# A change to a kernel

A Trainium2 kernel in Tile. Each change is traced through the code before it is run; then its result is given, and at the end why.

## The inputs

From the reference program:

~~~python
D_MODEL = 1024
BATCH = 1
SEQ = 256
DEPTH = 2
PLE_DIM = 256
D_FF = 2816
D_RNN = D_MODEL
RNN_BLOCKS = 16
RNN_BW = D_RNN // RNN_BLOCKS
CONV_W = 4
RG_C = 8.0
N_HEADS = 8
HEAD_DIM = 128
D_ATTN = N_HEADS * HEAD_DIM
Q_BLOCK = 128
N_IN = 2 * D_RNN + 3 * D_ATTN + N_HEADS + 2 * D_MODEL
EPS = 1e-6
GRID_W = 64
CTX_LEN = 256
A_HEADS = 4
A_KV_HEADS = 2
B_HEADS = 4
B_KV_HEADS = 2
Q_WIDTH = (A_HEADS + B_HEADS) * HEAD_DIM
KV_WIDTH = 2 * (A_KV_HEADS + B_KV_HEADS) * HEAD_DIM
BLOCK = 128
WINDOW = 128
ROPE_THETA = 10000.0
FNET_GROUPS = 4
CONV_W_2 = 3
N_MOD = 6
N_ATTN_LAYERS = (DEPTH + 1) // 2
N_FOURIER_LAYERS = DEPTH // 2
F32 = jnp.float32
_drawn_inputs = setup_inputs
def setup_inputs(seed=0):
    out = dict(first_inputs(seed))
    for name, value in second_inputs(seed + 1).items():
        if name != "x":
            out[name + "_2"] = value
    return out
def setup_inputs(seed=0):
    import zlib
    import numpy as np
    out = dict(_drawn_inputs(seed))
    spreads = {}
    factors = {'merge_b': 8.0,
     'rg_ba': 8.0,
     'rg_bx': 8.0,
     'q_norm': 6.101,
     'k_norm': 6.807,
     'ple_norm': 4.831,
     'ple_b_gate': 8.0,
     'norm_g_2': 3.253,
     'q_norm_g_2': 8.0,
     'k_norm_g_2': 8.0,
     'sink_2': 64.0,
     'ffn_conv_b_2': 5.802}
    for name, (base, spread) in spreads.items():
        noise = np.random.default_rng([zlib.crc32(name.encode()), seed]).standard_normal(out[name].shape)
        drawn = base * np.exp(spread * noise) if base else spread * noise
        out[name] = __import__('jax').numpy.asarray(drawn.astype(out[name].dtype))
    for name, factor in factors.items():
        out[name] = (out[name] * factor).astype(out[name].dtype)
    return out
~~~

## The kernel

This version passes the check below. Parts that the changes do not touch are left out, as marked.

~~~python
import math
from contextlib import ExitStack
import numpy as np
import concourse.bass as bass
import concourse.tile as tile
from concourse import mybir
from concourse.masks import make_identity
F32 = mybir.dt.float32
F32R = mybir.dt.float32r
I32 = mybir.dt.int32
AF = mybir.ActivationFunctionType
ALU = mybir.AluOpType
PSUM = bass.MemoryType.PSUM
P = 128
S = 256
D = 1024
DFF = 2816
NH = 8
HD = 128
CTX = 256
EPS = 1e-6
BIG = 3.0e38
N_UNITS = 610
N_MOD_UNITS = 224
ROWS = ["ffn1_norm", "mix_norm", "ffn2_norm", "ple_norm", "ple_b_gate"]
ROW_FINAL = 10
SLOTS = {"a": 22, "r": 9, "y": 8, "g": 4, "t": 4, "row": 4, "bg": 2, "bg2": 2, "xn": 4}
BANKS = {"ps": 3, "acc": 4, "bg": 1}
UNIT = 1024
N_W, N_SPLIT = 3, 5
TAIL = 4
C_MB, C_CW, C_CB, C_BA, C_BX, C_LAM, C_FB, C_QG, C_KG = 0, 16, 48, 56, 64, 72, 80, 81, 82
C_L1 = 83
C_FCW, C_FCB = 2 * C_L1, 2 * C_L1 + 132
C_L2 = 176
C_C = 2 * C_L1 + 2 * C_L2
C_CC = C_C + 8
N_COLS = C_CC + 8
class Kernel:
    def __init__(self, tc, A, out):
        self.tc, self.nc, self.A, self.out = tc, tc.nc, A, out
        self.specs, self.mod_specs = [], []
        self.uid = 0
    def nm(self, s):
        self.uid += 1
        return f"{s}_{self.uid}"
    def t(self, tag, shape, dt=F32, bufs=1):
        return self.pool.tile(shape, dt, tag=tag, name=self.nm(tag), bufs=bufs)
    def m2(self, tag, dt=F32):
        return self.t(tag, [P, 512], dt, SLOTS[tag])
    def sm(self, n, dt=F32):
        return self.t("sm" + self.stream, [P, 16], dt, 12)[:, :n]
    def ps(self, tag="ps"):
        return self.psp.tile([P, 512], F32, tag=tag, name=self.nm(tag), bufs=BANKS[tag])
    def raw_unit(self, spec):
        i = len(self.specs)
        self.specs.append(spec)
        w = self.t("w", [P, UNIT], F32, N_W)
        self.nc.sync.dma_start(w, self.A["W"][i])
        return w
    def split(self, w):
        wh = self.t("wh", [P, UNIT], F32R, N_SPLIT)
        self.nc.scalar.copy(wh, w)
        wl = self.t("wl", [P, UNIT], F32R, N_SPLIT)
        self.nc.vector.tensor_tensor(wl, w, wh.bitcast(F32), ALU.subtract)
        return wh, wl
    def unit(self, name, layer, r0, nk, c0, ncol):
        wh, wl = self.split(self.raw_unit((name, layer, r0, nk, c0, ncol)))
        return (
            wh.rearrange("p (k c) -> p k c", k=nk),
            wl.rearrange("p (k c) -> p k c", k=nk),
        )
    def units_a(self, name, layer, c0):
        return [self.unit(name, layer, 256 * j, 2, c0, 512) for j in range(4)]
    def units_b(self, name, layer, c0):
        return [self.unit(name, layer, 0, 8, c0 + P * j, P) for j in range(2)]
    def unit_c(self, name, layer, kc):
        wh, wl = self.unit(name, layer, P * kc, 1, 0, D)
        return wh[:, 0], wl[:, 0]
    def mm3(self, ps, ah, al, bh, bl, start, stop):
        mm = self.nc.tensor.matmul
        mm(ps, ah, bh, start=start, stop=False)
        mm(ps, ah, bl, start=False, stop=False)
        mm(ps, al, bh, start=False, stop=stop)
    def group_a(self, xT, t, us):
        xh, xl = xT
        ps = self.ps()
        tk = slice(t * P, t * P + P)
        for kc in range(8):
            wh, wl = us[kc // 2]
            self.mm3(ps, xh[:, kc, tk], xl[:, kc, tk], wh[:, kc % 2], wl[:, kc % 2], kc == 0, kc == 7)
        return ps
    def group_a2(self, xT, us):
        xh, xl = xT
        ps = [self.ps(), self.ps()]
        for kc in range(8):
            wh, wl = us[kc // 2]
            for t in range(2):
                tk = slice(t * P, t * P + P)
                self.mm3(ps[t], xh[:, kc, tk], xl[:, kc, tk], wh[:, kc % 2], wl[:, kc % 2], kc == 0, kc == 7)
        return ps
    def group_b(self, xT, u):
        ps = self.ps()
        for j in range(2):
            wh, wl = u[j]
            for kc in range(8):
                xh, xl = xT(kc)
                self.mm3(ps[:, j * S : j * S + S], wh[:, kc], wl[:, kc], xh, xl, kc == 0, kc == 7)
        return ps
    def outer_c(self, name, layer, pieces, after, tail=TAIL):
        n = len(pieces)
        acc = [[self.ps("acc"), self.ps("acc")] for _ in range(2)]
        us = {}
        def step(kc, t):
            if kc not in us:
                us[kc] = self.unit_c(name, layer, kc)
            wh, wl = us[kc]
            ph, pl = pieces[kc]
            tk = slice(t * P, t * P + P)
            for hf in range(2):
                c = slice(hf * 512, hf * 512 + 512)
                self.mm3(acc[t][hf], ph[:, tk], pl[:, tk], wh[:, c], wl[:, c],
                         kc == 0, kc == n - 1)
        tail = min(tail, n)
        for kc in range(n - tail):
            step(kc, 0)
            step(kc, 1)
        for t in range(2):
            for kc in range(n - tail, n):
                step(kc, t)
            after(t, acc[t])
    def hi_lo(self, src, hi, lo, eng=None):
        self.nc.scalar.copy(hi, src)
        (eng or self.nc.vector).tensor_tensor(lo, src, hi.bitcast(F32), ALU.subtract)
    def rsqrt(self, v, n):
        nc = self.nc
        i, y, vm, t = self.sm(n, I32), self.sm(n), self.sm(n), self.sm(n)
        nc.vector.tensor_scalar(i, v.bitcast(I32), 1, None, ALU.logical_shift_right)
        nc.vector.tensor_scalar(y.bitcast(I32), i, -1, 0x5F3759DF, ALU.mult, ALU.add)
        nc.vector.tensor_scalar(vm, v, -0.5, None, ALU.mult)
        for _ in range(3):
            if n == 1:
                nc.vector.scalar_tensor_tensor(t, y, y, vm, ALU.mult, ALU.mult)
            else:
                nc.vector.tensor_tensor(t, y, y, ALU.mult)
                nc.vector.tensor_tensor(t, t, vm, ALU.mult)
            nc.vector.scalar_tensor_tensor(y, t, 1.5, y, ALU.add, ALU.mult)
        return y
    def rstd2(self, halves, junk):
        nc = self.nc
        s, v = self.sm(2), self.sm(1)
        for j in range(2):
            nc.scalar.activation(junk[j], halves[j], AF.Square, accum_out=s[:, j : j + 1])
        nc.vector.tensor_tensor(v, s[:, 0:1], s[:, 1:2], ALU.add)
        nc.vector.tensor_scalar(v, v, 1.0 / D, EPS, ALU.mult, ALU.add)
        return self.rsqrt(v, 1)
    def head_rstd(self, ps, nh):
        nc = self.nc
        s, v = self.sm(nh), self.sm(nh)
        for h in range(nh):
            junk = self.t("jk", [P, HD], F32, 2)
            nc.scalar.activation(junk, ps[:, h * HD : h * HD + HD], AF.Square, accum_out=s[:, h : h + 1])
        nc.vector.tensor_scalar(v, s, 1.0 / HD, EPS, ALU.mult, ALU.add)
        return self.rsqrt(v, nh)
    def row(self, src, tag="row"):
        r = [self.m2(tag), self.m2(tag)]
        for j in range(2):
            self.nc.sync.dma_start(r[j], src[:, j * 512 : j * 512 + 512].to_broadcast([P, 512]))
        return r
    def prow(self, name, layer):
        k = ROW_FINAL if layer is None else 2 * ROWS.index(name) + layer
        return self.row(self.A["rows"][k : k + 1, :])
    def normed(self, x, g, sh=None):
        nc = self.nc
        xn = [self.m2("xn"), self.m2("xn")]
        r = self.rstd2(x, xn)
        for j in range(2):
            nc.vector.scalar_tensor_tensor(xn[j], x[j], r, g[j], ALU.mult, ALU.mult)
            if sh is not None:
                nc.vector.tensor_tensor(xn[j], xn[j], sh[j], ALU.add)
        return xn
    def transpose4(self, src, tag="ps"):
        ps = self.ps(tag)
        for c in range(4):
            self.nc.tensor.transpose(ps[:, c * P : c * P + P], src[:, c * P : c * P + P], self.ident)
        return ps
    def to_xT(self, xn, xT, t):
        for j in range(2):
            ps = self.transpose4(xn[j], "acc")
            o = (slice(None), slice(4 * j, 4 * j + 4), slice(t * P, t * P + P))
            self.hi_lo(ps.rearrange("p (k c) -> p k c", k=4), xT[0][o], xT[1][o])
    def new_xT(self):
        return [self.t(f"xT{i}", [P, 8, S], F32R, 1) for i in range(2)]
    def norm_T(self, g, sh=None):
        xT = self.new_xT()
        def tile_(t):
            self.to_xT(self.normed(self.x[t], g, sh), xT, t)
        return xT, tile_
    def add_scaled(self, f):
        def up(t, acc):
            for hf in range(2):
                x = self.x[t][hf]
                self.nc.vector.scalar_tensor_tensor(x, acc[hf], f, x, ALU.mult, ALU.add)
        return up
    def ffn_up(self, name, layer, xT, act, nxt=lambda: None):
        nc = self.nc
        pieces = {}
        ug = self.units_a(name, layer, 0)
        uu = self.units_a(name, layer, DFF)
        sides = []
        for us in (ug, uu):
            pT = [self.ps("acc"), self.ps("acc")]
            pair = self.group_a2(xT, us) if us is uu else None
            for t in range(2):
                ps = pair[t] if pair else self.group_a(xT, t, us)
                a = self.m2("r")
                nc.scalar.copy(a, ps)
                for c in range(4):
                    o = (c % 2) * S + t * P
                    nc.tensor.transpose(pT[c // 2][:, o : o + P], a[:, c * P : c * P + P], self.ident)
            sides.append(pT)
        for j in range(2):
            pieces[2 * j], pieces[2 * j + 1] = act(sides[0][j], sides[1][j], 2 * j)
        xf = lambda kc: (xT[0][:, kc], xT[1][:, kc])
        for c in range(4, 22, 2):
            g = self.group_b(xf, self.units_b(name, layer, c * P))
            u = self.group_b(xf, self.units_b(name, layer, DFF + c * P))
            pieces[c], pieces[c + 1] = act(g, u, c)
        return [pieces[c] for c in range(22)]
    def parts(self, h, tag, eng=None):
        hi, lo = self.m2(tag, F32R), self.m2(tag, F32R)
        self.hi_lo(h, hi, lo, eng)
        return [(hi[:, j * S : j * S + S], lo[:, j * S : j * S + S]) for j in range(2)]
    def swiglu(self, g, u, c):
        nc = self.nc
        s = self.m2("r")
        nc.scalar.activation(s, g, AF.Silu)
        h = self.m2("r")
        nc.vector.tensor_tensor(h, s, u, ALU.mult)
        return self.parts(h, "a", nc.gpsimd)
    def col(self, k, n=1):
        return self.cols[:, k : k + n]
    def softplus_neg(self, lam):
        nc = self.nc
        n = lam.shape[1]
        na, e = self.sm(n), self.sm(n)
        nc.vector.scalar_tensor_tensor(na, lam, -1.0, lam, ALU.mult, ALU.min)
        nc.scalar.activation(e, na, AF.Exp)
        lp = self.sm(n)
        self.log1p_half(lp, e, self.sm)
        m = self.sm(n)
        nc.vector.tensor_scalar(m, lam, -1.0, 0.0, ALU.mult, ALU.max)
        nc.vector.scalar_tensor_tensor(lp, lp, 2.0, m, ALU.mult, ALU.add)
        return lp
# ... lines 255 to 268 left out
    def decay(self, layer, xT):
# ... lines 270 to 272 left out
        wh, wl = self.split(w)
        ps = self.ps("bg")
        for kc in range(8):
# ... lines 276 to 288 left out
        ds = self.dsc.tile([8, S], F32, tag="dsc", name=self.nm("dsc"))
# ... lines 290 to 318 left out
    def heads_T(self, src, scale=None):
        nc = self.nc
        ps = self.transpose4(src, "acc")
        o = self.m2("a")
        if scale is None:
            nc.scalar.copy(o, ps)
        else:
            nc.scalar.activation(o, ps, AF.Copy, scale=scale)
        return o
    def mixer(self, layer, xT, after):
# ... lines 329 to 331 left out
        R, A_ = 2048, 5120
# ... lines 333 to 336 left out
        for which, c0 in ((0, R), (1, R + 1024), (2, R + 2048)):
# ... lines 338 to 356 left out
        yT, oT, gates = [], [], []
# ... lines 358 to 365 left out
        def merge_gates(i):
            sig = []
            for w in range(2):
                ps = self.group_b(xf, self.units_b(name, layer, A_ + 8 + 1024 * w + 256 * i))
                m = self.m2("g")
                for j in range(2):
                    sl = slice(j * S, j * S + S)
                    k = base + C_MB + 8 * w + 2 * i + j
                    nc.scalar.activation(m[:, sl], ps[:, sl], AF.Tanh, scale=0.5, bias=self.colh[:, k : k + 1])
                sig.append(m)
            sigs.append(sig)
        merge_gates(0)
        merge_gates(1)
        for i in range(4):
            sig = sigs[i]
            pa = self.group_b(lambda kc: yT[kc], self.units_b("w_rnn_out", layer, 256 * i))
            nc.vector.scalar_tensor_tensor(sig[0], sig[0], 1.0, pa, ALU.add, ALU.mult)
            pb = self.group_b(lambda kc: oT[kc], self.units_b("w_attn_out", layer, 256 * i))
            nc.vector.scalar_tensor_tensor(sig[1], sig[1], 1.0, pb, ALU.add, ALU.mult)
            nc.vector.tensor_tensor(sig[0], sig[0], sig[1], ALU.add)
            mT += self.parts(sig[0], "a")
            if i < 2:
                merge_gates(i + 2)
        self.stream = "n"
        self.outer_c("w_o", layer, mT, after)
    def recurrent(self, layer, xf, b, gates):
        nc = self.nc
        base = C_L1 * layer
        rxc, thr, thi, tv, rg = [], [], [], [], []
        for i in (2 * b, 2 * b + 1):
            ps = self.group_b(xf, self.units_b("w_in", layer, 256 * i))
            m = self.m2("r")
            for j in range(2):
# ... lines 399 to 402 left out
                for k in range(1, 4):
                    nc.vector.scalar_tensor_tensor(o[:, k:], p_[:, : S - k], cw(3 - k), o[:, k:],
                                                   ALU.mult, ALU.add)
            rxc.append(m)
        for gi, (lst, cb) in enumerate(((thr, C_BA), (thi, C_BX))):
            w = self.t("gate", [P, 512], F32, 1)
            nc.sync.dma_start(w, self.A["gates"][layer, gi, b])
            for i in range(2):
                ps = self.ps("bg")
                m = self.m2("r")
                for j in range(2):
                    c = 4 * b + 2 * i + j
                    sl = slice(j * S, j * S + S)
                    nc.tensor.matmul(ps[:, sl], w[:, (2 * i + j) * P : (2 * i + j + 1) * P], rxc[i][:, sl],
                                     start=True, stop=True)
                    nc.scalar.activation(m[:, sl], ps[:, sl], AF.Tanh, scale=0.5,
                                         bias=self.colh[:, base + cb + c : base + cb + c + 1])
                lst.append(m)
        for i in range(2):
            tt, ee = self.m2("r"), thr[i]
            for j in range(2):
                c = 8 * layer + 4 * b + 2 * i + j
                sl = slice(j * S, j * S + S)
                p2, n4 = self.sp2[:, c : c + 1], self.sp4n[:, c : c + 1]
                nc.scalar.activation(tt[:, sl], thr[i][:, sl], AF.Tanh, scale=p2, bias=p2)
# ... lines 428 to 431 left out
            nc.vector.tensor_scalar(thi[i], thi[i], -1.0, 1.0, ALU.mult, ALU.add)
            tv.append(tt)
        for i in range(2):
            ps = self.group_b(xf, self.units_b("w_in", layer, 1024 + 512 * b + 256 * i))
            m = self.m2("r")
            nc.scalar.copy(m, ps)
            rg.append(m)
        return rxc, thi, tv, rg
    def recurrent_end(self, st):
# ... lines 441 to 447 left out
        for i in range(2):
            nc.vector.tensor_tensor(rxc[i], rxc[i], tv[i], ALU.mult)
            for j in range(2):
                sl = slice(j * S, j * S + S)
                nc.vector.tensor_tensor_scan(tv[i][:, sl], a[i][:, sl], rxc[i][:, sl], 0.0, ALU.mult, ALU.add)
            nc.vector.scalar_tensor_tensor(rg[i], tv[i], 0.5, rg[i], ALU.mult, ALU.mult)
            out += self.parts(rg[i], "y", nc.gpsimd)
        return out
    def attend_pair(self, hp, qk, v, mask):
        nc = self.nc
        po = self.ps("acc")
        for hh in range(2):
            h = 2 * hp + hh
            hs = slice((h % 4) * HD, (h % 4) * HD + HD)
            g = 2 * (h // 4)
            pT = self.ps("acc")
            for t in range(2):
                ps = self.ps("acc")
                for kt in range(t + 1):
                    nc.tensor.matmul(ps[:, kt * P : kt * P + P], qk[0][g + t][:, hs], qk[1][g + kt][:, hs],
# ... lines 468 to 476 left out
            nc.tensor.matmul(o[:, P:], v[g + 1][:, hs], pv[:, 2 * P : 3 * P], start=False, stop=True)
        return self.parts(po, "a")
    def softmax(self, ps, mask, init=-BIG):
        nc = self.nc
        n = ps.shape[1]
        e = self.m2("t")[:, :n]
        m, nm, s = self.sm(1), self.sm(1), self.sm(1)
        if mask is None:
            nc.vector.tensor_reduce(nm, ps, mybir.AxisListType.X, ALU.max, negate=True)
            nc.scalar.activation(e, ps, AF.Exp, bias=nm, accum_out=s)
        else:
            nc.vector.tensor_tensor_reduce(e, ps, mask, 1.0, init, ALU.subtract, ALU.max, m)
            nc.vector.tensor_scalar(nm, m, -1.0, None, ALU.mult)
            nc.scalar.activation(e, e, AF.Exp, bias=nm, accum_out=s)
        if not isinstance(init, float):
            es = self.sm(1)
            nc.scalar.activation(es, init, AF.Exp, bias=nm)
            nc.vector.tensor_tensor(s, s, es, ALU.add)
        r = self.sm(1)
        nc.vector.reciprocal(r, s)
        nc.vector.tensor_scalar(e, e, r, None, ALU.mult)
        return e
    def ple_begin(self, layer):
        nc = self.nc
        pt = self.m2("g")
        nc.sync.dma_start(pt, self.A["pT"][layer])
        pp = self.parts(pt, "g")
        us = [self.unit_c("ple_w_proj", layer, k) for k in range(2)]
        res = []
        for t in range(2):
            tk = slice(t * P, t * P + P)
            for hf in range(2):
                c = slice(hf * 512, hf * 512 + 512)
                ps = self.ps("bg")
                for k in range(2):
                    self.mm3(ps, pp[k][0][:, tk], pp[k][1][:, tk], us[k][0][:, c], us[k][1][:, c], k == 0, k == 1)
                o = self.m2("y")
                nc.scalar.copy(o, ps)
                res.append(o)
        return res
    def ple(self, layer, xT, brow, after):
        nc = self.nc
        pp = self.ple_begin(layer)
        for g in range(2):
            us = self.units_a("ple_w_gate", layer, 512 * g)
            for t in range(2):
                ps = self.group_a(xT, t, us)
                th = self.m2("r")
                nc.vector.tensor_tensor(th, ps, brow[g], ALU.add)
                nc.scalar.activation(th, th, AF.Tanh, scale=0.5)
                nc.vector.scalar_tensor_tensor(th, th, 1.0, pp[2 * t + g], ALU.add, ALU.mult)
                x = self.x[t][g]
                nc.vector.scalar_tensor_tensor(x, th, 0.5, x, ALU.mult, ALU.add)
                if g == 1:
                    after(t)
    def mods_group(self, layer, g, sc):
        nc = self.nc
        acc = self.m2("bg")
        for q in range(8):
            i = len(self.mod_specs)
            self.mod_specs.append((layer, q, g))
            w = self.t("wm", [P, 512], F32, 2)
            nc.sync.dma_start(w, self.A["M"][i])
            o = acc if q == 0 else w
            nc.gpsimd.tensor_tensor(o, w, sc[:, q : q + 1].to_broadcast([P, 512]), ALU.mult)
            if q:
                nc.gpsimd.tensor_tensor(acc, acc, w, ALU.add)
        return acc
    def mods_sum(self, acc, dst):
        nc = self.nc
        ah, al = self.m2("bg2", F32R), self.m2("bg2", F32R)
        self.hi_lo(acc, ah, al, nc.gpsimd)
        ps = self.ps("bg")
        nc.tensor.matmul(ps, self.ones_r, ah, start=True, stop=False)
        nc.tensor.matmul(ps, self.ones_r, al, start=False, stop=True)
        o = self.t("gate", [P, 512], F32, 1)[0:1, :]
        nc.scalar.copy(o, ps[0:1, :])
        nc.sync.dma_start(dst, o)
    def mods_rows(self, layer, raw, n, ctx):
# ... lines 556 to 565 left out
        nc.vector.tensor_tensor(m[:, : 8 * n], m[:, : 8 * n], b[:, : 8 * n], ALU.add)
        sl = lambda k: slice(8 * k, 8 * k + 8)
        todo = [(1, 0, True)] + ([] if n == 2 else [(2, 1, False), (4, 2, True), (5, 3, False)])
        for k, gk, one in todo:
            if one:
                nc.vector.scalar_tensor_tensor(m[:, sl(k)], m[:, sl(k)], 1.0, g[:, sl(gk)], ALU.add, ALU.mult)
            else:
                nc.vector.tensor_tensor(m[:, sl(k)], m[:, sl(k)], g[:, sl(gk)], ALU.mult)
        fin = self.dsc.tile([n, D], F32, tag=f"fin{layer}{ctx}", name=self.nm("fin"))
        nc.sync.dma_start(fin.rearrange("r (p j) -> p r j", p=P), m[:, : 8 * n].rearrange("p (r j) -> p r j", j=8))
        return fin
    def mods_plan(self):
        for key, layer, n, sc in (("c", 0, 6, self.sc), ("x", 0, 2, self.scc), ("d", 1, 6, self.sc)):
            raw = self.dsc.tile([n, D], F32, tag=f"raw{key}", name=self.nm("raw"))
            last = None
            for g in range(2 * n + 1):
                if g < 2 * n:
                    acc = self.mods_group(layer, g, sc)
                if last is not None:
                    k = g - 1
                    self.mods_sum(last, raw[k // 2 : k // 2 + 1, (k % 2) * 512 : (k % 2) * 512 + 512])
                last = acc
                yield
            self.fin[key] = self.mods_rows(layer, raw, n, key)
            yield
    def mrow(self, key, k):
        return self.row(self.fin[key][k : k + 1, :], "y")
    def add_normed(self, g):
        nc = self.nc
        def up(t, acc):
            tmp = [self.m2("xn"), self.m2("xn")]
            r = self.rstd2(acc, tmp)
            for hf in range(2):
                nc.vector.scalar_tensor_tensor(tmp[hf], acc[hf], r, g[hf], ALU.mult, ALU.mult)
                x = self.x[t][hf]
                nc.vector.tensor_tensor(x, x, tmp[hf], ALU.add)
        return up
    def rope_tables(self):
        nc = self.nc
# ... lines 605 to 611 left out
        for i in range(2):
            per = []
            both = self.m2("r").rearrange("p (t k d) -> p t k d", t=2, k=2)
            for t in range(2):
                o = both[:, t]
                nc.vector.tensor_tensor(o[:, 0], tab[:, t, 0], gq[:, i], ALU.mult)
                for hf in range(2):
                    nc.vector.tensor_tensor(sw(o[:, 1])[:, :, hf], sw(tab[:, t, 1])[:, :, hf],
                                            sw(gq[:, i])[:, :, 1 - hf], ALU.mult)
                per.append(o)
            out.append(per)
        return out, gq
    def rope(self, out, src, tab, nh):
# ... lines 625 to 630 left out
        v4 = lambda a, k: a.rearrange("p (b k f) -> p b k f", k=2, f=32)[:, :, k]
        for hf in range(2):
            for hd in range(nh):
                c = slice(hd * HD, hd * HD + HD)
                nc.vector.tensor_tensor(v4(tmp[:, c], hf), v4(src[:, c], 1 - hf), v4(tab[:, 1], hf), ALU.mult)
        nc.vector.tensor_tensor(out, out, tmp[:, :n], ALU.add)
    def ctx_T(self):
# ... lines 638 to 640 left out
        for t in range(2):
# ... lines 642 to 645 left out
            for j in range(2):
                hi, lo = self.m2("a", F32R), self.m2("a", F32R)
                self.hi_lo(self.transpose4(xn[j], "bg"), hi, lo)
                hc[t][j] = (hi.rearrange("p (k c) -> p k c", k=4), lo.rearrange("p (k c) -> p k c", k=4))
        return hc
    def group_ctx(self, hc, t, us):
        ps = self.ps()
        for kc in range(8):
            wh, wl = us[kc // 2]
            hi, lo = hc[t][kc // 4]
            self.mm3(ps, hi[:, kc % 4], lo[:, kc % 4], wh[:, kc % 2], wl[:, kc % 2], kc == 0, kc == 7)
        return ps
    def attention2(self, hc, xT, after, norm_tiles):
# ... lines 659 to 664 left out
        for t in range(2):
            m = self.m2("g")
            nc.gpsimd.memset(m, 0.0)
            if t == 0:
                v = m[:, 256 + P :]
                nc.gpsimd.affine_select(v, v, [[-1, P]], ALU.is_ge, BIG, base=0, channel_multiplier=1)
            else:
                v = m[:, 256 : 256 + P]
                nc.gpsimd.affine_select(v, v, [[1, P]], ALU.is_ge, BIG, base=0, channel_multiplier=-1)
            bmask.append(m)
        kT = [[self.m2("a"), self.m2("a")] for _ in range(2)]
        vt = [[None] * 4, [None] * 4]
        def kv(g, ps, kt):
# ... lines 678 to 683 left out
            if g == 0:
                r = self.head_rstd(ps, 2)
                kn = self.m2("t")[:, :256]
                if kt < 2:
                    for h in range(2):
                        c = slice(h * HD, h * HD + HD)
                        nc.vector.scalar_tensor_tensor(k[:, c], ps[:, c], r[:, h : h + 1], gq[:, 1], ALU.mult,
                                                       ALU.mult)
                else:
                    nc.vector.tensor_tensor(
                        kn.rearrange("p (h d) -> p h d", h=2), src.rearrange("p (h d) -> p h d", h=2),
                        r.rearrange("p (h o) -> p h o", o=1).to_broadcast([P, 2, HD]), ALU.mult)
                    self.rope(k, kn, tabs[2][kt - 2], 2)
            elif kt < 2:
                nc.scalar.copy(k, src)
            else:
                kn = self.m2("t")[:, :256]
                nc.scalar.copy(kn, src)
                self.rope(k, kn, tabs[0][kt - 2], 2)
            pT = self.ps("acc")
            for h in range(2):
                nc.tensor.transpose(pT[:, h * P : h * P + P], k[:, h * P : h * P + P], self.ident)
# ... lines 706 to 708 left out
        for g in range(2):
            us = self.units_a(name, 0, 1024 + 512 * g)
            for t in range(2):
                kv(g, self.group_ctx(hc, t, us), t)
            for t in range(2):
                kv(g, self.group_a(xT, t, us), 2 + t)
        qT = [[None] * 2, [None] * 2]
        for g in range(2):
            us = self.units_a(name, 0, 512 * g)
            for t in range(2):
                ps = self.group_a(xT, t, us)
                qn, q = self.m2("t"), self.m2("t")
                if g == 0:
                    r = self.head_rstd(ps, 4)
                    nc.vector.tensor_tensor(
                        qn.rearrange("p (h d) -> p h d", h=4), ps.rearrange("p (h d) -> p h d", h=4),
                        r.rearrange("p (h o) -> p h o", o=1).to_broadcast([P, 4, HD]), ALU.mult)
                else:
                    nc.scalar.copy(qn, ps)
                self.rope(q, qn, tabs[1 - g][t], 4)
                qT[g][t] = self.heads_T(q, HD ** -0.5)
        oT = []
        for g in range(2):
            for hp in range(2):
                po = self.ps("acc")
                for hh in range(2):
                    h = 2 * hp + hh
                    for t in range(2):
                        ps = self.ps("acc")
                        nc.tensor.matmul(ps, qT[g][t][:, h * HD : h * HD + HD], kT[g][hp], start=True, stop=True)
                        if g == 0:
                            e = self.softmax(ps, None)
                        else:
                            e = self.softmax(ps, bmask[t], sink[:, h : h + 1])
                        pT = self.ps("acc")
                        for c in range(4):
                            nc.tensor.transpose(pT[:, c * P : c * P + P], e[:, c * P : c * P + P], self.ident)
                        pv = self.m2("t")
                        nc.scalar.copy(pv, pT)
                        o = po[:, hh * S + t * P : hh * S + t * P + P]
                        for c in range(4):
                            nc.tensor.matmul(o, vt[g][c][:, hp * HD : hp * HD + HD], pv[:, c * P : c * P + P],
                                             start=c == 0, stop=c == 3)
                oT += self.parts(po, "a")
        self.outer_c("attn_w_out", 0, oT, after)
    def fourier(self, rows, after):
        nc = self.nc
        g, sh = rows
        dft = []
        for t in range(2):
            a = self.m2("t")
            nc.sync.dma_start(a, self.A["dft"][t * P : t * P + P, :512])
            b = self.m2("t")
            nc.sync.dma_start(b[:, :256], self.A["dft"][t * P : t * P + P, 512:])
            ah, al, bh, bl = (self.m2("r", F32R) for _ in range(4))
            self.hi_lo(a, ah, al)
            self.hi_lo(b[:, :256], bh[:, :256], bl[:, :256])
            dft.append((ah, al, bh, bl))
        hp = []
        def tile_(t):
            xn = self.normed(self.x[t], g, sh)
            hs = []
            for j in range(2):
                hi, lo = self.m2("a", F32R), self.m2("a", F32R)
                self.hi_lo(xn[j], hi, lo)
                hs.append((hi, lo))
            hp.append(hs)
        def rest():
            fT = []
            uv = []
            for c in range(8):
                ps = self.ps()
                cc = slice((c % 4) * P, (c % 4) * P + P)
                for t in range(2):
                    hi, lo = hp[t][c // 4]
                    self.mm3(ps, hi[:, cc], lo[:, cc], dft[t][0], dft[t][1], t == 0, t == 1)
                uv.append(self.parts(ps, "a"))
            for grp in range(4):
                ps = self.ps()
                for dc in range(2):
                    o = ps[:, dc * S : dc * S + S]
                    cc = slice(dc * P, dc * P + P)
                    for k in range(2):
                        (uh, ul), (vh, vl) = uv[2 * grp + k]
                        ch, cl, sh_, sl_ = dft[k]
                        self.mm3(o, ch[:, cc], cl[:, cc], uh, ul, k == 0, False)
                        self.mm3(o, sh_[:, cc], sl_[:, cc], vh, vl, False, k == 1)
                fT += self.parts(ps, "a")
            self.outer_c("fourier_w_out", 0, fT, after)
        return tile_, rest
    def convglu(self, layer):
        nc = self.nc
        base = C_L2 * layer
        def act(g, u, c):
            res = []
            for side, ps in ((0, g), (22, u)):
                m = self.m2("r")
                for j in range(2):
                    k = side + c + j
                    p_, o = ps[:, j * S : j * S + S], m[:, j * S : j * S + S]
                    cw = lambda i: self.col(base + C_FCW + 44 * i + k)
                    nc.scalar.activation(o, p_, AF.Identity, scale=cw(1), bias=self.col(base + C_FCB + k))
                    nc.vector.scalar_tensor_tensor(o[:, 1:], p_[:, : S - 1], cw(0), o[:, 1:], ALU.mult, ALU.add)
                    nc.vector.scalar_tensor_tensor(o[:, : S - 1], p_[:, 1:], cw(2), o[:, : S - 1], ALU.mult, ALU.add)
                res.append(m)
            s, h = res
            nc.scalar.activation(s, s, AF.Silu)
            nc.vector.tensor_tensor(h, h, s, ALU.mult)
            return self.parts(h, "a", nc.gpsimd)
        return act
    def setup(self, ctx):
        nc, tc = self.nc, self.tc
        self.stream = "n"
        self.pool = ctx.enter_context(tc.tile_pool(name="sb", bufs=1))
        self.psp = ctx.enter_context(tc.tile_pool(name="pp", bufs=1, space=PSUM))
        self.dsc = ctx.enter_context(tc.tile_pool(name="dr", bufs=1, space=bass.MemoryType.DRAM))
        self.x = []
        for t in range(2):
            xt = [self.t(f"x{t}{j}", [P, 512]) for j in range(2)]
            for j in range(2):
                nc.sync.dma_start(xt[j], self.A["x"][t * P : t * P + P, j * 512 : j * 512 + 512])
            self.x.append(xt)
        self.ident = self.t("ident", [P, P])
        make_identity(nc, self.ident)
# ... lines 833 to 843 left out
        for i in range(2):
            b = C_L1 * i
            q = self.t(f"qkg{i}", [P, 1])
            nc.vector.scalar_tensor_tensor(q, self.col(b + C_QG), HD ** -0.5, self.col(b + C_KG), ALU.mult, ALU.mult)
            self.qkg.append(q)
            sp = self.softplus_neg(self.col(b + C_LAM, 8))
            nc.vector.tensor_scalar(self.sp2[:, 8 * i : 8 * i + 8], sp, 2.0, None, ALU.mult)
# ... lines 851 to 856 left out
    def build(self):
        nc = self.nc
        with ExitStack() as ctx:
            self.setup(ctx)
            mods = self.mods_plan()
            def bg(n):
                for _ in range(n):
                    next(mods, None)
            def then(up, tile_):
                def f(t, acc):
                    up(t, acc)
                    tile_(t)
                return f
# ... lines 870 to 873 left out
            for i in range(2):
                h = self.ffn_up("ffn1_w_in", i, xT, self.swiglu)
                bg(5)
                xT, nt = self.norm_T(self.prow("mix_norm", i))
                self.outer_c("ffn1_w_out", i, h, then(half, nt))
                xT2, nt = self.norm_T(self.prow("ffn2_norm", i))
                self.mixer(i, xT, then(half, nt))
                bg(5)
                h = self.ffn_up("ffn2_w_in", i, xT2, self.swiglu)
                bg(5)
                xT, nt = self.norm_T(self.prow("ple_norm", i))
                self.outer_c("ffn2_w_out", i, h, then(half, nt))
                brow = self.prow("ple_b_gate", i)
                if i == 0:
                    xT2, nt = self.norm_T(self.prow("ffn1_norm", 1))
                    self.ple(i, xT, brow, nt)
                    xT = xT2
                else:
                    bg(1000)
                    hc = self.ctx_T()
                    fr = self.prow(None, None)
                    def last(t):
                        y = self.normed(self.x[t], fr)
                        for j in range(2):
                            nc.vector.tensor_copy(self.x[t][j], y[j])
                    self.ple(i, xT, brow, last)
            xT, nt = self.norm_T(self.mrow("c", 1), self.mrow("c", 0))
            g1 = self.mrow("c", 2)
            up = self.add_normed(g1)
            rows2 = {}
            nx = {}
            def begin(key, k):
                nx[key, k] = self.norm_T(self.mrow(key, k + 1), self.mrow(key, k))
            begin2 = self.norm_T(self.mrow("c", 4), self.mrow("c", 3))
            self.attention2(hc, xT, then(up, begin2[1]), nt)
            h = self.ffn_up("ffn_w_up", 0, begin2[0], self.convglu(0))
            up = self.add_normed(self.mrow("c", 5))
            ft, rest = self.fourier((self.mrow("d", 1), self.mrow("d", 0)),
                                    lambda t, acc: fin1(t, acc))
            self.outer_c("ffn_w_down", 0, h, then(up, ft))
            up1 = self.add_normed(self.mrow("d", 2))
            xT, nt = self.norm_T(self.mrow("d", 4), self.mrow("d", 3))
            fin1 = then(up1, nt)
            rest()
            h = self.ffn_up("ffn_w_up", 1, xT, self.convglu(1))
            up = self.add_normed(self.mrow("d", 5))
            def store(t):
                for j in range(2):
                    nc.sync.dma_start(self.out[t * P : t * P + P, j * 512 : j * 512 + 512], self.x[t][j])
            self.outer_c("ffn_w_down", 1, h, then(up, store))
        assert len(self.specs) == N_UNITS, len(self.specs)
        assert len(self.mod_specs) == N_MOD_UNITS, len(self.mod_specs)
WEIGHTS_2 = {
    "attn_w_in": "attn_w_in_2", "attn_w_out": "attn_w_out_2", "fourier_w_out": "fourier_w_out_2",
    "ffn_w_up": "ffn_w_up_2", "ffn_w_down": "ffn_w_down_2",
}
def lay_units(inp, specs):
    W = np.zeros((len(specs), P, UNIT), np.float32)
    for i, sp in enumerate(specs):
        if sp[0] == "f":
            w = inp["w_in"][sp[1]][:, 5120:5128].reshape(8, P, 8).transpose(1, 0, 2)
            W[i].reshape(P, 8, P)[:, :, :8] = w
        else:
            name, layer, r0, nk, c0, ncol = sp
            a = inp[WEIGHTS_2.get(name, name)][layer]
            W[i] = a[r0 : r0 + nk * P, c0 : c0 + ncol].reshape(nk, P, ncol).transpose(1, 0, 2).reshape(P, UNIT)
    return W
def lay_gates(inp):
    G = np.zeros((2, 2, 8, P, P), np.float32)
    for k, nme in enumerate(("rg_wa", "rg_wx")):
        for b in range(16):
            r = (b % 2) * 64
            G[:, k, b // 2, r : r + 64, r : r + 64] = inp[nme][:, b]
    return G.reshape(2, 2, 2, 4, P, P).transpose(0, 1, 2, 4, 3, 5).reshape(2, 2, 2, P, 512)
def lay_mods(inp, specs):
    M = np.empty((len(specs), P, 512), np.float32)
    for i, (layer, q, g) in enumerate(specs):
        M[i] = inp["mod_w_2"][layer][P * q : P * q + P, 512 * g : 512 * g + 512]
    return M
def lay_cols(inp):
    def pack(a):
        return np.asarray(a, np.float32).reshape(-1, P).T
# ... lines 956 to 966 left out
def shape_constants():
    k = np.arange(256)
    ang = 2 * np.pi * (np.outer(k, k) % 256) / 256
    dft = np.concatenate([np.cos(ang), np.sin(ang), -np.sin(ang)], 1) / 16
    nf = HD // 4
    inv = np.float32(10000.0) ** (-np.arange(nf, dtype=np.float32) / np.float32(nf))
# ... lines 973 to 978 left out
    rope = rope.reshape(2, P, 2, P).transpose(1, 0, 2, 3)
    return dft.astype(np.float32), np.ascontiguousarray(rope, dtype=np.float32)
def lay(inputs, k):
    inp = {n: np.asarray(v) for n, v in inputs.items()}
    dft, rope = shape_constants()
    rows = [inp[n] for n in ROWS] + [inp["final_norm"][None]]
    return {
        "W": lay_units(inp, k.specs), "M": lay_mods(inp, k.mod_specs), "gates": lay_gates(inp), "cols": lay_cols(inp),
        "rows": np.concatenate(rows, 0), "x": inp["x"][0], "ctx": inp["ctx_2"][0],
        "pT": inp["p"][:, 0].transpose(0, 2, 1).reshape(2, 2, P, S).transpose(0, 2, 1, 3).reshape(2, P, 512),
        "mod_b": inp["mod_b_2"], "norm_g": inp["norm_g_2"], "q_norm_g": inp["q_norm_g_2"],
        "k_norm_g": inp["k_norm_g_2"], "sink": inp["sink_2"], "dft": dft, "rope": rope,
    }
SHAPES = {
    "W": (N_UNITS, P, UNIT), "gates": (2, 2, 2, P, 512), "M": (N_MOD_UNITS, P, 512), "cols": (P, N_COLS), "rows": (11, D), "x": (S, D),
    "ctx": (CTX, D), "pT": (2, P, 512), "mod_b": (2, 6 * D), "norm_g": (2, 4, D), "q_norm_g": (1, HD),
    "k_norm_g": (1, HD), "sink": (1, 4), "dft": (S, 768), "rope": (P, 2, 2, P),
}
def program():
    import concourse.bacc as bacc
    nc = bacc.Bacc("TRN2", target_bir_lowering=False, num_devices=1)
    A = {n: nc.dram_tensor(f"in_{n}", s, F32, kind="ExternalInput").ap() for n, s in SHAPES.items()}
    out = nc.dram_tensor("out_0", (S, D), F32, kind="ExternalOutput").ap()
    with tile.TileContext(nc) as tc:
        k = Kernel(tc, A, out)
        k.build()
    return nc, k
def kernel(**inputs):
    from concourse.bass_utils import run_bass_kernel_spmd
    nc, k = program()
    arrays = {f"in_{n}": np.ascontiguousarray(a) for n, a in lay(inputs, k).items()}
    r = run_bass_kernel_spmd(nc, [arrays], core_ids=[0])
    return r.results[0]["out_0"].reshape(1, S, D)
~~~

## The check

Each version is built for the chip and then run in the instruction-level simulator with its race detector on. The run must end, and the outputs must be finite and agree with the reference within bounds. A version can fail by a data race, a semaphore race, a deadlock, NaN or inf, wrong values, a read of memory that it has not written, or a refusal by the build. The simulator fills memory that was never written with NaN and refuses most reads of bytes that still belong to an earlier tile. Tile gives a tile its slot at its first write; tiles of one tag take their slots in the order in which the code first writes them, while other ready work may be reordered; a deadlock over slots is found when the kernel is built.

## Change 1, to the kernel above

~~~diff
--- before.py
+++ after.py
@@ -74,9 +74,12 @@
         return [self.unit(name, layer, 256 * j, 2, c0, 512) for j in range(4)]
     def units_b(self, name, layer, c0):
         return [self.unit(name, layer, 0, 8, c0 + P * j, P) for j in range(2)]
-    def unit_c(self, name, layer, kc):
-        wh, wl = self.unit(name, layer, P * kc, 1, 0, D)
-        return wh[:, 0], wl[:, 0]
+    def unit_c(self, name, layer, kc, tag=None):
+        w = self.raw_unit((name, layer, P * kc, 1, 0, D))
+        if tag is None:
+            wh, wl = self.split(w)
+            return [(wh[:, c : c + 512], wl[:, c : c + 512]) for c in (0, 512)]
+        return [self.hi_lo(w[:, c : c + 512], self.m2(tag, F32R), self.m2(tag, F32R)) for c in (0, 512)]
     def mm3(self, ps, ah, al, bh, bl, start, stop):
         mm = self.nc.tensor.matmul
         mm(ps, ah, bh, start=start, stop=False)
@@ -107,31 +110,31 @@
                 xh, xl = xT(kc)
                 self.mm3(ps[:, j * S : j * S + S], wh[:, kc], wl[:, kc], xh, xl, kc == 0, kc == 7)
         return ps
-    def outer_c(self, name, layer, pieces, after, tail=TAIL):
+    def outer_c(self, name, layer, pieces, after, spare=("r", "r", "t")):
         n = len(pieces)
         acc = [[self.ps("acc"), self.ps("acc")] for _ in range(2)]
-        us = {}
-        def step(kc, t):
-            if kc not in us:
-                us[kc] = self.unit_c(name, layer, kc)
-            wh, wl = us[kc]
-            ph, pl = pieces[kc]
+        tail = min(TAIL + len(spare), n)
+        def step(i, t, w):
+            ph, pl = pieces[i]
             tk = slice(t * P, t * P + P)
             for hf in range(2):
-                c = slice(hf * 512, hf * 512 + 512)
-                self.mm3(acc[t][hf], ph[:, tk], pl[:, tk], wh[:, c], wl[:, c],
-                         kc == 0, kc == n - 1)
-        tail = min(tail, n)
-        for kc in range(n - tail):
-            step(kc, 0)
-            step(kc, 1)
+                self.mm3(acc[t][hf], ph[:, tk], pl[:, tk], *w[hf], i == 0, i == n - 1)
+        for i in range(n - tail):
+            w = self.unit_c(name, layer, i)
+            step(i, 0, w)
+            step(i, 1, w)
+        us = {}
         for t in range(2):
-            for kc in range(n - tail, n):
-                step(kc, t)
+            for i in range(n - tail, n):
+                if t == 0:
+                    k = i - (n - tail) - TAIL
+                    us[i] = self.unit_c(name, layer, i, spare[k] if k >= 0 else None)
+                step(i, t, us[i])
             after(t, acc[t])
     def hi_lo(self, src, hi, lo, eng=None):
         self.nc.scalar.copy(hi, src)
         (eng or self.nc.vector).tensor_tensor(lo, src, hi.bitcast(F32), ALU.subtract)
+        return hi, lo
     def rsqrt(self, v, n):
         nc = self.nc
         i, y, vm, t = self.sm(n, I32), self.sm(n), self.sm(n), self.sm(n)
@@ -506,10 +509,9 @@
         for t in range(2):
             tk = slice(t * P, t * P + P)
             for hf in range(2):
-                c = slice(hf * 512, hf * 512 + 512)
                 ps = self.ps("bg")
                 for k in range(2):
-                    self.mm3(ps, pp[k][0][:, tk], pp[k][1][:, tk], us[k][0][:, c], us[k][1][:, c], k == 0, k == 1)
+                    self.mm3(ps, pp[k][0][:, tk], pp[k][1][:, tk], *us[k][hf], k == 0, k == 1)
                 o = self.m2("y")
                 nc.scalar.copy(o, ps)
                 res.append(o)
@@ -750,7 +752,7 @@
                             nc.tensor.matmul(o, vt[g][c][:, hp * HD : hp * HD + HD], pv[:, c * P : c * P + P],
                                              start=c == 0, stop=c == 3)
                 oT += self.parts(po, "a")
-        self.outer_c("attn_w_out", 0, oT, after)
+        self.outer_c("attn_w_out", 0, oT, after, ("r", "r", "t", "g"))
     def fourier(self, rows, after):
         nc = self.nc
         g, sh = rows
@@ -776,13 +778,15 @@
         def rest():
             fT = []
             uv = []
-            for c in range(8):
-                ps = self.ps()
-                cc = slice((c % 4) * P, (c % 4) * P + P)
+            for c0 in (0, 3, 6):
+                chunks = range(c0, min(c0 + 3, 8))
+                ps = {c: self.ps() for c in chunks}
                 for t in range(2):
-                    hi, lo = hp[t][c // 4]
-                    self.mm3(ps, hi[:, cc], lo[:, cc], dft[t][0], dft[t][1], t == 0, t == 1)
-                uv.append(self.parts(ps, "a"))
+                    for c in chunks:
+                        cc = slice((c % 4) * P, (c % 4) * P + P)
+                        hi, lo = hp[t][c // 4]
+                        self.mm3(ps[c], hi[:, cc], lo[:, cc], dft[t][0], dft[t][1], t == 0, t == 1)
+                uv += [self.parts(ps[c], "a") for c in chunks]
             for grp in range(4):
                 ps = self.ps()
                 for dc in range(2):
@@ -794,7 +798,7 @@
                         self.mm3(o, ch[:, cc], cl[:, cc], uh, ul, k == 0, False)
                         self.mm3(o, sh_[:, cc], sl_[:, cc], vh, vl, False, k == 1)
                 fT += self.parts(ps, "a")
-            self.outer_c("fourier_w_out", 0, fT, after)
+            self.outer_c("fourier_w_out", 0, fT, after, ("t", "g"))
         return tile_, rest
     def convglu(self, layer):
         nc = self.nc
@@ -910,7 +914,7 @@
             up = self.add_normed(self.mrow("c", 5))
             ft, rest = self.fourier((self.mrow("d", 1), self.mrow("d", 0)),
                                     lambda t, acc: fin1(t, acc))
-            self.outer_c("ffn_w_down", 0, h, then(up, ft))
+            self.outer_c("ffn_w_down", 0, h, then(up, ft), ("r", "r", "t", "g"))
             up1 = self.add_normed(self.mrow("d", 2))
             xT, nt = self.norm_T(self.mrow("d", 4), self.mrow("d", 3))
             fin1 = then(up1, nt)
@@ -920,7 +924,7 @@
             def store(t):
                 for j in range(2):
                     nc.sync.dma_start(self.out[t * P : t * P + P, j * 512 : j * 512 + 512], self.x[t][j])
-            self.outer_c("ffn_w_down", 1, h, then(up, store))
+            self.outer_c("ffn_w_down", 1, h, then(up, store), ("r", "r", "t", "g"))
         assert len(self.specs) == N_UNITS, len(self.specs)
         assert len(self.mod_specs) == N_MOD_UNITS, len(self.mod_specs)
 WEIGHTS_2 = {
~~~

### Trace

1. The diff, hunk by hunk.
- `unit_c` gains `tag`. With None it splits into `wh`/`wl` and returns two half pairs; with a tag it writes four [128,512] F32R tiles of that tag.
- `outer_c` gains `spare`. The tail becomes `min(TAIL + len(spare), n)`, and late tail units go into spare tags.
- `hi_lo` returns `hi, lo`.
- `ple_begin` indexes `us[k][hf]`.
- `attn_w_out`, `ffn_w_down` 0 and `ffn_w_down` 1 pass `("r","r","t","g")`; `fourier_w_out` passes `("t","g")`; the others default to `("r","r","t")`.
- `rest` computes chunks in threes, t outermost, on tag `ps`.
- `SLOTS`, `BANKS` and `N_SPLIT` are unchanged: r 9, t 4, g 4, a 22, y 8; ps 3, acc 4; splits 5.

2. `unit_c` operands. `w` is [128,1024]; the halves are `w[:, 0:512]` and `w[:, 512:1024]`. With nk = 1 the old `wh[:, 0]` had the same layout, so the untagged slices name the same columns. The tagged path writes `hi` by `scalar.copy` and `lo` by a vector subtract, SBUF to SBUF, into F32R tiles as `split` does. `hi_lo` must return for this list to be usable, and the added `return hi, lo` provides it. `*w[hf]` unpacks into `bh, bl` of `mm3`. Closed.

3. Unit order. Does the tail still append each spec once, in ascending order? The main loop takes i = 0..n-tail-1 and the tail creates units only under `if t == 0`. For n = 22 and four spares, tail = 8: 0..13, then 14..21. For n = 8 and four spares, tail = 8 and the main loop is empty. Each unit appears once, so 610 stands. `start` is `i == 0`, issued for both t in either case, and `stop` is i = n-1. Closed.

4. Split slots. In the tail `k = i - (n - tail) - TAIL` is -4..-1 for the first four units, which use `wh`/`wl`, and 0.. for the spares. Four splits are held across t = 0 and t = 1, out of five slots. The next producer of splits follows the outer product and does not feed it. Closed.

5. `ple_begin`. `us[k][hf]` is the pair for half hf, formerly column slice c. Same bytes. Closed.

6. `rest` chunks. Groups are 0-2, 3-5, 6-7, so at most three `ps` banks, equal to `BANKS["ps"] = 3`. Each group accumulates in its own bank, so one `start` cannot clear another's has_written bits; the Trainium skill's PSUM page makes a zero region one bank by the quadrants written. For tag a, `hp` holds 8 tiles. After chunks 0-2 there are 6 `uv` tiles, 14 in all. Chunk 3 is the last reader of half j = 0, so after group 3-5 there are 12 `uv` and 4 `hp`, 16; at the end 16 `uv` plus at most 4. This is below 22. Closed.

7. Spare slots in the layer loop, default `("r","r","t")`. This needs 8 r and 4 t tiles held until t = 1's matmuls. For `ffn1_w_out`, `swiglu` makes `s` and `h` in r, last read by the multiply into `h` and by `parts`, ahead of the outer product. `after` is `then(half, nt)`, where `nt` runs `normed` and `to_xT`: tags xn, sm, xT0, xT1 and PSUM acc, no r or t. The acc tiles of `to_xT` can take the two banks of `acc[0]` once `up` has read them, while t = 1 keeps its own two. For `w_o`, n = 8 and tail = 7; printed r tiles there are consumed in `recurrent` or by `recurrent_end`. Part of `mixer` is left out and is not guessed at. No fault seen.

8. `attn_w_out` takes r, r, t, g. `bmask` holds two g tiles, last read in the softmax before the outer product; the two r tiles `both` of `rope_tables` are last read in `rope`. All of these readers precede the last `oT` in dataflow or can run without the outer product's results. Part of `attention2` is left out. Nothing printed blocks it.

9. `ffn_w_down` 0: who holds tag r during this outer product? In `build` the order is `h = self.ffn_up(...)`, then `ft, rest = self.fourier(...)`, then `self.outer_c("ffn_w_down", 0, h, then(up, ft), ("r", "r", "t", "g"))`, then later `rest()`. The body of `fourier` runs at its call and writes, for each t, `ah, al, bh, bl = (self.m2("r", F32R) for _ in range(4))`. Two trips give 8 r tiles.

10. When are those eight released? Their readers are in `rest`: `dft[t][0], dft[t][1]` in the chunk loop, and all four members through `ch, cl, sh_, sl_ = dft[k]` in the `grp` loop. `rest()` is called after this `outer_c`. So 8 of the 9 r slots stay taken, with one free.

11. The outer product by hand: n = 22, tail = 8. Units 0..13 run through splits, and 14..17 are the held splits. i = 18 has k = 0, so `spare[0]` = "r": its list makes four r tiles. The first `hi` takes the ninth slot; its `lo` needs a tenth. i = 19 asks for four more. Total demand is 8 + 8 = 16 over 9 slots.

12. Could the slot wait be met by reordering? The `lo` tile waits for a `dft` tile to be released, that is, for the `grp` matmuls (or, for `ah`/`al`, those as well). These read `uv`, made from `hp`, which `tile_` fills from `self.normed(self.x[t], g, sh)` inside `after`. `after(0, ...)` follows `up`, which reads `acc[0]` only after its stop matmul at i = 21, and that accumulation includes i = 18 with this very weight half. Hence unit 18 waits on `rest`, which waits on `x`, which waits on unit 18. Tiles of one tag are first written in code order and `dft` comes first, so the spare tiles cannot jump ahead. The cycle closes.

13. The contrast confirms the conflict: `fourier_w_out` receives `("t","g")`, and at that point `dft` may have been released. Tag t at `ffn_w_down` 0 holds only `a` and `b`, read by `hi_lo` beforehand, so t is free; r alone is blocked. For `ffn_w_down` 1, `rest()` has already run, so r is free and `store` takes no r. No fault there.

14. Weighing. The arithmetic, unit order, PSUM use and operands hold. The shortage of r slots at `ffn_w_down` 0 is certain on every schedule: eight `dft` tiles outlive an outer product that needs eight more of nine. The forecast is a deadlock over slots, found when the kernel is built.

Verdict before the run: it deadlocks (chance of passing: 3 in 100).

### Result

The version deadlocked.

~~~text
DeadlockException: Deadlock detected!
Tile y_3852_19336 (needed by I-19338, InstDMACopy from kernel.py::171) is waiting for a slot of tag 'y' of pool 'sb' (bufs=8); all of that tag's slots are held by y_3714_18764, y_3715_18765, y_3716_18768, y_3717_18769, y_3718_18772, y_3719_18773, y_3850_19332, y_3851_19333.
Tile r_3792_19107 (needed by I-19109, InstTensorTensor from kernel.py::136) is waiting for a slot of tag 'r' of pool 'sb' (bufs=9); all of that tag's slots are held by r_3722_18780, r_3723_18781, r_3724_18782, r_3725_18783, r_3728_18792, r_3729_18793, r_3730_18794, r_3731_18795, r_3791_19106.
Tile w_3916_19638 (needed by I-19639, InstDMACopy from kernel.py::59) is waiting for a slot of tag 'w' of pool 'sb' (bufs=3); all of that tag's slots are held by w_3790_19104, w_3795_19120, w_3913_19626.
Tile wh_3914_19628 (needed by I-19629, InstTensorCopy from kernel.py::63) is waiting for a slot of tag 'wh' of pool 'sb' (bufs=5); all of that tag's slots are held by wh_3899_19556, wh_3902_19574, wh_3905_19592, wh_3908_19604, wh_3911_19616.
If the tiles on a line above must be live at the same time, raise bufs= for their tag or give some of them another tag.
  line 1012, in kernel: nc, k = program()
  line 1006, in program: with tile.TileContext(nc) as tc:
~~~

## Trying a fix

Steps 9 to 12 found it: r_3722 to r_3725 and r_3728 to r_3731 are the eight `dft` tiles, r_3791 is the first spare `hi`, and r_3792 its `lo`. The repair needs eight tiles for two units outside r; tag a recycles spent pieces and keeps the tail.

~~~diff
--- before.py
+++ after.py
@@ -915,5 +915,5 @@
             ft, rest = self.fourier((self.mrow("d", 1), self.mrow("d", 0)),
                                     lambda t, acc: fin1(t, acc))
-            self.outer_c("ffn_w_down", 0, h, then(up, ft), ("r", "r", "t", "g"))
+            self.outer_c("ffn_w_down", 0, h, then(up, ft), ("t", "g", "a", "a"))
             up1 = self.add_normed(self.mrow("d", 2))
             xT, nt = self.norm_T(self.mrow("d", 4), self.mrow("d", 3))
~~~

Tag r is no longer asked for there. Units 0 to 13 free 14 of the 22 a tiles; 8 held pieces, 8 spare tiles and 4 `hp` tiles of `after(0)` make 20. The other 4 `hp` tiles follow the last matmul, when pieces and spares are free. The waits on y and w should clear with it. The remaining risk is a hidden holder of t or g in omitted lines, or a later fault; both look small. Chance of passing: 90 in 100.

The patched version passed the check.

The run confirms that spares on t, g and a let the build finish and the outputs agree; the patched version was not run on a chip. The patch cures the fault for the check and keeps the tail of eight units. It gives up slack in tag a, where 20 of 22 slots can be taken at once. Another place would be `fourier`, with `dft` made at the start of `rest`; no run tested that.

## Why change 1 failed

The rule comes from the check's slot discipline and from the message: tiles of one tag that must live at once have to fit its slots, and a wait is hopeless when the release depends on the waiter. Before the change the tail took its weights only from `wh`/`wl`, so this outer product wrote no r tile while `dft` held eight of nine.

On a chip. The build stops while the instructions are being ordered, so no program exists and nothing reaches a chip.

The trace in hindsight. The forecast was right. Steps 9 to 12 decided it, and they hold; the message names the same second tile as step 11.

Steps 7 and 8 rested partly on left-out lines of `mixer` and `attention2` and said so. The patched version keeps the default spares, the four spares of `attn_w_out` and of `ffn_w_down` 1, and the grouped chunks of `rest`. So the doubts closed in steps 6, 7, 8 and 13 are settled for the build and the simulator. The trace named no second fault, and the run showed none.

To carry over. When a change borrows a pool tag's slots for tiles held through a loop, count every tile of that tag that is live beside them, whether it was written before the loop or is written in it, as by `after`. Where they do not all fit, check whether the release that the next tile waits for depends on the loop's own result.
